# A change to a kernel

A Trainium2 kernel in Tile. Each change is traced through the code before it is run; then its result is given, and at the end why.

## The inputs

From the reference program:

~~~python
D_MODEL = 1024
BATCH = 1
SEQ = 512
DEPTH = 1
DEC_BATCH = 1
DEC_SEQ = 64
PAST_LEN = 1024
CHUNK = 64
D_MIX = D_MODEL
N_HEADS = 8
HEAD_DIM = 64
ATTN_DIM = N_HEADS * HEAD_DIM
IDX_HEADS = 8
IDX_DIM = 64
TOPK_MAX = 256
CONV_DIM = D_MIX - ATTN_DIM
CONV_WIDTH = 31
D_FF = 4 * D_MODEL
Q_BLOCK = CHUNK
EPS = 1e-6
NEG_INF = -1e30
PROJ_SIZES = (ATTN_DIM, ATTN_DIM, ATTN_DIM, IDX_HEADS * IDX_DIM, IDX_DIM, IDX_HEADS, CONV_DIM, CONV_DIM)
PROJ_DIM = int(sum(PROJ_SIZES))
PROJ_SPLITS = tuple(int(v) for v in np.cumsum(PROJ_SIZES)[:-1])
kernel_name = "hybrid_dsa_conformer_stream_step"
_drawn_inputs = setup_inputs
def setup_inputs(seed: int = 0) -> dict:
    key = jax.random.key(seed)
    ks = jax.random.split(key, 24)
    nrm = lambda k, shape, scale: jax.random.normal(k, shape, jnp.float32) * scale
    return {
        "x_prompt": nrm(ks[0], (BATCH, SEQ, D_MODEL), 1.0),
        "x_sample": nrm(ks[1], (DEC_BATCH, DEC_SEQ, D_MODEL), 1.0),
        "c_prompt": nrm(ks[2], (BATCH, D_MODEL), 1.0),
        "c_sample": nrm(ks[3], (DEC_BATCH, D_MODEL), 1.0),
        "cache_k": nrm(ks[4], (DEPTH, DEC_BATCH, PAST_LEN, N_HEADS, HEAD_DIM), 1.0),
        "cache_v": nrm(ks[5], (DEPTH, DEC_BATCH, PAST_LEN, N_HEADS, HEAD_DIM), 1.0),
        "cache_kidx": nrm(ks[6], (DEPTH, DEC_BATCH, PAST_LEN, IDX_DIM), 1.0),
        "state_conv": nrm(ks[7], (DEPTH, DEC_BATCH, CONV_WIDTH - 1, CONV_DIM), 0.5),
        "w_ada": nrm(ks[8], (DEPTH, D_MODEL, 6 * D_MODEL), 0.5 * D_MODEL ** -0.5),
        "b_ada": nrm(ks[9], (DEPTH, 6 * D_MODEL), 0.02),
        "norm1_g": 1.0 + nrm(ks[10], (DEPTH, D_MODEL), 0.02),
        "w_in": nrm(ks[11], (DEPTH, D_MODEL, PROJ_DIM), D_MODEL ** -0.5),
        "conv_w": nrm(ks[12], (DEPTH, CONV_WIDTH, CONV_DIM), CONV_WIDTH ** -0.5),
        "conv_b": nrm(ks[13], (DEPTH, CONV_DIM), 0.02),
        "conv_ln_g": 1.0 + nrm(ks[14], (DEPTH, CONV_DIM), 0.02),
        "conv_ln_b": nrm(ks[15], (DEPTH, CONV_DIM), 0.02),
        "w_out": nrm(ks[16], (DEPTH, D_MIX, D_MODEL), D_MIX ** -0.5),
        "norm2_g": 1.0 + nrm(ks[17], (DEPTH, D_MODEL), 0.02),
        "w_ff1": nrm(ks[18], (DEPTH, D_MODEL, D_FF), D_MODEL ** -0.5),
        "w_ff2": nrm(ks[19], (DEPTH, D_FF, D_MODEL), D_FF ** -0.5),
        "final_g": 1.0 + nrm(ks[20], (D_MODEL,), 0.02),
    }
def setup_inputs(seed=0):
    import zlib
    import numpy as np
    out = dict(_drawn_inputs(seed))
    spreads = {}
    factors = {'cache_k': 3.119,
     'norm1_g': 2.803,
     'conv_b': 8.0,
     'conv_ln_g': 26.945,
     'conv_ln_b': 25.196,
     'norm2_g': 6.245,
     'final_g': 8.379}
    for name, (base, spread) in spreads.items():
        noise = np.random.default_rng([zlib.crc32(name.encode()), seed]).standard_normal(out[name].shape)
        drawn = base * np.exp(spread * noise) if base else spread * noise
        out[name] = __import__('jax').numpy.asarray(drawn.astype(out[name].dtype))
    for name, factor in factors.items():
        out[name] = (out[name] * factor).astype(out[name].dtype)
    return out
~~~

## The kernel

This version passes the check below. Parts that the changes do not touch are left out, as marked.

~~~python
from contextlib import ExitStack
import concourse.bass as bass
import concourse.tile as tile
from concourse import mybir
from concourse._compat import with_exitstack
FT = mybir.dt.float32
FR = mybir.dt.float32r
BF = mybir.dt.bfloat16
I32 = mybir.dt.int32
AF = mybir.ActivationFunctionType
OP = mybir.AluOpType
AX = mybir.AxisListType
D = 1024
NK = 8
SEQ, SAMP = 512, 64
TOK = SEQ + SAMP
HALF = TOK // 2
JS = (slice(0, HALF), slice(HALF, TOK))
LS = (slice(0, 320), slice(320, TOK))
LT = ((0, 128), (128, 128), (256, 64), (320, 128), (448, 128))
SEGS = (((0, HALF, 0),), ((0, SEQ - HALF, 0), (SEQ - HALF, HALF, 1)))
PAST = 1024
KEYS = PAST + SAMP
KH = KEYS // 2
CH = ((0, 512), (512, 1024), (1024, KEYS))
NKEY = (128, 256, 384, 512)
TOPS = 256
FF = 4096
NP_ = 4
KP = FF // 128 // NP_
W = 31
ADA = 10
VEC, PEC = (0, 3), (1, 2)
P = dict(PRW=30, TPE=5, CS0=43, KYW=5, TAP=2, T0=20, IDX=2, TKS=12, ATT=4, SMP=6, MOD=21, CPW=15, MODL=6, S0=4, KEYW=5, TAPW=8, SCW=14, MODW=20, QIW=6, CSW=16, TKW=9, TK2=2, TKP=2, ATW=6, SMW=6, TT=3, CN1=8, CN2=21, CN3=8, RT=3, CNW=17)
HALO = W - 1
UW = HALO + SEQ + HALO + SAMP
CW = UW - HALO
CT = CW // 3
RW = CT + 28
EPS = 1e-6
NEG = -1e30
SENT = -3e38
FMAX = 3.4028234663852886e38
BIG = 1e33
SLOPES = [2.0 ** -(h + 1) for h in range(8)]
C_Q, C_K, C_V, C_QI, C_KI, C_GA, C_GB = 0, 512, 1024, 1536, 2048, 2120, 2632
WI_SCALE = 0.3535533845424652 * 0.125
SH1, SC1, G1, SH2, SC2, G2 = range(6)
R_B, R_G1, R_G2, R_CB, R_LG, R_LB, R_N = 0, 48, 56, 64, 68, 72, 76
A, B, S = slice(0, 64), slice(64, 128), slice(SEQ, TOK)
def f(ap):
    return ap.bitcast(FT)
def pump(g, n):
    for _ in range(n):
        next(g, None)
def chain(*gs):
    for g in gs:
        yield from g
@with_exitstack
def step_kernel(ctx: ExitStack, tc: tile.TileContext, io):
    nc = tc.nc
    act, dve, pool, pe = nc.scalar, nc.vector, nc.gpsimd, nc.tensor
    def new_pool(stack, name, bufs=1):
        return stack.enter_context(tc.tile_pool(name=name, bufs=bufs, reuse_waits="tile"))
    cst = new_pool(ctx, "cst")
    wgt = new_pool(ctx, "wgt", 2)
    med = new_pool(ctx, "med", 8)
    sml = new_pool(ctx, "sml", 8)
    big = new_pool(ctx, "big", 13)
    ps = ctx.enter_context(tc.tile_pool(name="ps", bufs=1, space=bass.MemoryType.PSUM))
    def mt(shape, dt, name, tag="m", bufs=2):
        return med.tile(shape, dt, name=name, tag=tag, bufs=bufs)
    def bank(tag, bufs):
        return ps.tile([128, 512], FT, name="ps_" + tag, tag=tag, bufs=bufs)
    def p_acc():
        return bank("acc", 3)
    def p_lg():
        return bank("lg", 2)
    def p_tp():
        return bank("tp", 2)
    def p_av():
        return bank("av", 1)
    def copy_to(eng, out, in_, scale=None):
        if eng is act:
            act.activation(out, in_, AF.Copy, scale=1.0 if scale is None else scale)
        elif eng is pool:
            pool.tensor_scalar(out, in_, 1.0, 1.0, op0=OP.mult, op1=OP.mult)
        elif scale is None:
            eng.tensor_copy(out, in_)
        else:
            eng.tensor_scalar(out, in_, scale, None, op0=OP.mult)
    def sub(eng, out, a, b):
        eng.tensor_tensor(out, a, b, op=OP.subtract)
    x_p, x_s = io["x_prompt"][0], io["x_sample"][0]
    w_ada, w_in, w_out = io["w_ada"][0], io["w_in"][0], io["w_out"][0]
    w_ff1, w_ff2 = io["w_ff1"][0], io["w_ff2"][0]
    def xtile(i):
        return (x_p[128 * i:128 * i + 128], 128) if i < 4 else (x_s, SAMP)
    start = ExitStack()
    stp = new_pool(start, "start")
    rows = stp.tile([128, 128], FT, name="rows")
    crow = stp.tile([16, 128], FT, name="crow")
# ... lines 103 to 107 left out
    for i in range(5):
        src, n = xtile(i)
        t = stp.tile([128, D], FT, name=f"xtok{i}")
# ... lines 111 to 115 left out
    BLOCKS = ((0, 2), (2, 2), (4, 2), (6, 1), (7, 1))
    def load_block(b):
        f0, nf = BLOCKS[b]
        tiles = []
        for v in range(2):
            for kh in range(2):
                t = stp.tile([128, 4, 256], FT, name="ada", tag="ada", bufs=ADA)[:, :, :128 * nf]
                c0 = 1024 * v + 128 * f0
                nc.sync.dma_start(t, w_ada[512 * kh:512 * kh + 512, c0:c0 + 128 * nf].rearrange("(k p) c -> p k c", p=128))
                tiles.append(t)
        return tiles
    wraw = {}
    def load_w(name, src, r0, c0, n=128):
        raw = wgt.tile([128, NK, 128], FT, name="wraw", tag="wraw", bufs=3)
        nc.sync.dma_start(raw[:, :, :n], src[r0:r0 + 1024, c0:c0 + n].rearrange("(k p) c -> p k c", p=128))
        wraw[name] = (raw, n)
    def split_w(name, hi=None, lo=None, eng=pool):
        raw, n = wraw.pop(name)
        if hi is None:
            hi = wgt.tile([128, NK, 128], FR, name="whi", tag="whi", bufs=2)
            lo = wgt.tile([128, NK, 128], FR, name="wlo", tag="wlo", bufs=2)
        copy_to(act, hi[:, :, :n], raw[:, :, :n])
        sub(eng, lo[:, :, :n], raw[:, :, :n], f(hi[:, :, :n]))
        return hi, lo, n
    small = stp.tile([128, 2, 512], FT, name="small")
# ... lines 141 to 156 left out
    ident = cst.tile([128, 128], FT, name="ident")
    par = cst.tile([128, 128], FT, name="par")
    ones = cst.tile([128, 128], FT, name="ones")
    onec = cst.tile([128, 128], FT, name="onec")
    eps = cst.tile([128, 1], FT, name="eps")
    jp = stp.tile([128, 128], FT, name="jp")
# ... lines 163 to 172 left out
    cs = cst.tile([128, NK, 32], FT, name="cs")
    pool.memset(cs, 0.0)
    cols = cst.tile([128, 128], FT, name="cols")
    def columns():
        t = p_tp()
        pe.transpose(t[:, :16], crow, ident[:16, :16])
        for s in range(2):
            act.activation(cs[:, :, s], t[:, 8 * s:8 * s + 8], AF.Silu)
        t = p_tp()
        pe.transpose(t[:, :R_N], rows[:R_N, :], ident[:R_N, :R_N])
        copy_to(dve, cols[:, :R_N], t[:, :R_N])
    mod = cst.tile([128, 6, 2, 8], FT, name="mod")
    sel = cst.tile([128, 2, 2], FT, name="sel")
    iv = ident.rearrange("p (v h x) -> p v h x", h=2, x=32)
    dve.tensor_tensor(sel, iv[:, :, 0, 0:2], iv[:, :, 1, 0:2], op=OP.add)
    def mod_steps(g, f0, nf, operand):
# ... lines 189 to 200 left out
        for c in range(nf):
            pe.matmul(t[:, 4 * c:4 * c + 4], lhsT=m[:, 128 * c:128 * c + 128], rhs=sel, start=True, stop=True)
        r = slice(f0, f0 + nf)
        src = t[:, :4 * nf].rearrange("p (c v s) -> p v s c", v=2, s=2)
        def both(c0):
            return cols[:, None, c0:c0 + nf].to_broadcast([128, 2, nf])
        for v in range(2):
            dve.tensor_tensor(mod[:, 2 * g + v, :, r], src[:, v], both(R_B + 16 * g + 8 * v + f0), op=OP.add)
        if g != 1:
            o = mod[:, SC1 if g == 0 else SC2, :, r]
            dve.scalar_tensor_tensor(o, o, 1.0, both((R_G1 if g == 0 else R_G2) + f0), op0=OP.add, op1=OP.mult)
    ssq = cst.tile([128, 8], FT, name="ssq")
    hat = stp.tile([128, NK, TOK], FT, name="hat")
    def rms(i):
        t, n = xt[i]
        junk = mt([128, D], BF, "junk")
        r = ssq[:n, i:i + 1]
        act.activation(junk[:n], t[:n], AF.Square, accum_out=r)
        act.activation(r, r, AF.Sqrt, bias=eps[:n], scale=1.0 / D)
        dve.reciprocal(r, r)
        dve.tensor_scalar(t[:n], t[:n], r, None, op0=OP.mult)
    def turn_in(i):
        t, n = xt[i]
        for b in range(2):
            p = p_lg() if b else p_acc()
            for c in range(4):
                k = 4 * b + c
                pe.transpose(p[:, n * c:n * c + n], t[:n, 128 * k:128 * k + 128], ident[:n, :n])
            copy_to(act if b else dve, hat[:, 4 * b:4 * b + 4, 128 * i:128 * i + n],
                    p[:, :4 * n].rearrange("p (k c) -> p k c", k=4))
    hT = []
    def modulate(k):
        h = big.tile([128, 2, TOK], FR, name="h", tag="b")
        full = mt([128, TOK], FT, "hfull")
        for s, r in ((0, slice(0, SEQ)), (1, S)):
            a, b = mod[:, SC1, s, k:k + 1], mod[:, SH1, s, k:k + 1]
            act.activation(h[:, 0, r], hat[:, k, r], AF.Identity, scale=a, bias=b)
            dve.tensor_scalar(full[:, r], hat[:, k, r], a, b, op0=OP.mult, op1=OP.add)
        sub(dve, h[:, 1, :], full, f(h[:, 0, :]))
        hT.append(h)
    def mm3(out, w, src, cs_, first, last):
        hi, lo = w
        pe.matmul(out, lhsT=hi, rhs=src[:, 0, cs_], start=first, stop=False)
        pe.matmul(out, lhsT=hi, rhs=src[:, 1, cs_], start=False, stop=False)
        pe.matmul(out, lhsT=lo, rhs=src[:, 0, cs_], start=False, stop=last)
    behind = [None]
    raws, ready, side, flags = [], [], [], set()
    def w_cols(c0):
        return w_in[:, c0:c0 + 128].rearrange("(k p) c -> p k c", p=128)
    def w_rows(hf, mm):
        return w_out[512 * hf:512 * hf + 512, 256 * mm:256 * mm + 256].rearrange("(k p) c -> p k c", p=128)
    def f_rows(src, r0, c0):
        return src[r0:r0 + 1024, c0:c0 + 128].rearrange("(k p) c -> p k c", p=128)
    order = [w_cols(C_QI + 128 * p) for p in range(4)]
    for c in (1, 2, 3):
        order += [w_cols(C_GB + 128 * c), w_cols(C_GA + 128 * c)]
    for p in range(4):
        order += [w_cols(c0 + 128 * p) for c0 in (C_V, C_K, C_Q)]
    order += [w_rows(hf, mm) for hf in (1, 0) for mm in range(4)]
    for part in range(NP_):
        order += [f_rows(w_ff1, 0, 128 * (KP * part + m)) for m in range(KP)]
        order += [f_rows(w_ff2, 128 * KP * part, 128 * m) for m in range(NK)]
    stay = []
    def fetch():
        if order:
            raw = wgt.tile([128, 1024], FT, name="wraw", tag="wraw", bufs=3)
            src = order.pop(0)
            nc.sync.dma_start(raw.rearrange("p (k c) -> p k c", k=src.shape[1]), src)
            raws.append(raw)
    def split():
        if raws:
            raw = raws.pop(0)
            hi, lo = stay.pop(0)() if len(stay) > len(raws) + len(order) else [
                wgt.tile([128, 1024], FR, name=nm, tag=nm, bufs=2) for nm in ("whi", "wlo")]
            for c in (slice(0, 512), slice(512, 1024)):
                copy_to(act, hi[:, c], raw[:, c])
                behind[0] = pool.tensor_tensor(lo[:, c], raw[:, c], f(hi[:, c]), op=OP.subtract).ins
            ready.append((hi, lo))
    def take():
        fetch()
        w = ready.pop(0)
        split()
        return w
    def spawn(g, wait=1):
        side.append([wait, g])
    def tick():
        for e in list(side):
            e[0] -= 1
            if e[0] <= 0:
                try:
                    e[0] = next(e[1]) or 1
                except StopIteration:
                    side.remove(e)
    def until(cond):
        while not cond():
            tick()
    def mtile(evac):
        hi, lo = take()
        for j in range(2):
            t = p_acc()
            for k in range(NK):
                c = slice(128 * k, 128 * k + 128)
                mm3(t[:, :HALF], (hi[:, c], lo[:, c]), hT[k], JS[j], k == 0, k == NK - 1)
                tick()
            evac(j, t[:, :HALF], JS[j])
    def evac_stack(dst, scale):
        def go(j, p, cs_):
            copy_to(act, dst[A, 0, cs_], p[A], scale)
            copy_to(act, dst[B, 1, cs_], p[B], scale)
            for o, s, hi in ((dst[B, 0, cs_], A, dst[A, 0, cs_]), (dst[A, 1, cs_], B, dst[B, 1, cs_])):
                if scale is None:
                    sub(dve, o, p[s], f(hi))
                else:
                    dve.scalar_tensor_tensor(o, p[s], scale, f(hi), op0=OP.mult, op1=OP.subtract)
        return go
    kiw = mt([128, TOK], FT, "kiw")
    kip = big.tile([128, 2, TOK], FR, name="kip", tag="b")
    def evac_ki(j, p, cs_):
        copy_to(dve, kiw[:72, cs_], p[:72])
        copy_to(act, kip[A, 0, cs_], p[A])
        copy_to(act, kip[B, 0, cs_], p[A])
        sub(dve, kip[A, 1, cs_], p[A], f(kip[A, 0, cs_]))
        sub(dve, kip[B, 1, cs_], p[A], f(kip[A, 0, cs_]))
    banks = []
    fw = {}
    def first_w(m, eng):
        hl = [stp.tile([128, NK, 128], FR, name=f"fw{m}{z}") for z in range(2)]
        fw[m] = split_w(("ki", "gb0", "ga0")[m], *hl, eng=eng)
    def front(b):
        f0, nf = BLOCKS[b]
        g = mod_steps(0, f0, nf, lambda v, kh, kk: ada[b][2 * v + kh][:, kk, :])
        next(g)
        yield
        pump(g, 1)
        for k in range(f0, f0 + nf):
            modulate(k)
            yield
    def products(k, *ms):
        h = hT[k]
        for i in ((0, 1), (2,)):
            for m in ms:
                hi, lo, n = fw[m]
                for j in range(2):
                    t = banks[2 * m + j][:n, :HALF]
                    for z in i:
                        w, x = ((hi, 0), (lo, 0), (hi, 1))[z]
                        pe.matmul(t, lhsT=w[:, k, :n], rhs=h[:, x, JS[j]], start=k + z == 0, stop=k == NK - 1 and z == 2)
    cw = cst.tile([128, 4, W], FT, name="cw")
    us = cst.tile([128, 4, 32], FT, name="us")
    wcol = cst.tile([128, 128], FT, name="wcol")
    i4 = cst.tile([128, 32], FT, name="i4")
# ... lines 352 to 372 left out
    for i in range(5):
# ... lines 374 to 377 left out
        turn_in(i)
    def step(*todo):
        if not banks:
            banks.extend([p_acc(), p_acc(), p_acc(), p_lg(), p_lg(), p_av()])
        for e in todo:
            if isinstance(e, int):
                next(fr[e])
            else:
                products(*e)
# ... lines 387 to 400 left out
    ckr = big.tile([128, 8, 2, 64], FT, name="ckr", tag="b")
# ... lines 402 to 413 left out
    drm = mid.enter_context(tc.tile_pool(name="drm", bufs=1, space=bass.MemoryType.DRAM))
    def dt_(shape, dt, name):
        return mdp.tile(shape, dt, name=name, tag="d", bufs=7)
    def conv_pe(c):
# ... lines 418 to 420 left out
        ud = drm.tile([128, UW + 4], FT, name="ud", tag="ud", bufs=2)
# ... lines 422 to 440 left out
    yc = [mdp.tile([128, CW], FT, name=f"yc{c}") for c in range(4)]
    def glu_evac(c):
        u[c] = mdp.tile([128, UW + 4], FT, name="u", tag="u", bufs=4)
# ... lines 444 to 448 left out
        def evac_gb(j, p, cs_):
            act.activation(sig[:, cs_], p, AF.Sigmoid)
        def evac_ga(j, p, cs_):
            for a, b, s in SEGS[j]:
                o = HALO + HALF * j + a + HALO * s
                dve.tensor_tensor(u[c][:, o:o + b - a], p[:, a:b], sig[:, HALF * j + a:HALF * j + b], op=OP.mult)
        return evac_gb, evac_ga
    def conv_state(c):
        t = p_tp()
        for s, o in enumerate((SEQ, SEQ + HALO + SAMP)):
            pe.transpose(t[:HALO, 128 * s:128 * s + 128], u[c][:, o:o + HALO], ident)
        m = mt([128, 2, 128], FT, "cso")
        copy_to(act, m[:HALO], t[:HALO, :256].rearrange("p (s x) -> p s x", s=2))
        for s, nm in enumerate(("conv_prompt", "conv_sample")):
            nc.sync.dma_start(io[nm][0, 0][:, 128 * c:128 * c + 128], m[:HALO, s])
        yield
    def glu(c):
        evac_gb, evac_ga = glu_evac(c)
        mtile(evac_gb)
        mtile(evac_ga)
        spawn(conv_state(c), P["CSW"])
        flags.add(("glu", c))
    def conv_taps(c):
        for j in range(W):
            src, w = u[c][:, j:j + CW], cw[:, c, j:j + 1]
            if j == 0:
                dve.tensor_scalar(yc[c], src, w, cols[:, R_CB + c:R_CB + c + 1], op0=OP.mult, op1=OP.add)
            else:
                dve.scalar_tensor_tensor(yc[c], src, w, yc[c], op0=OP.mult, op1=OP.add)
            yield
# ... lines 479 to 482 left out
    qi = [big.tile([128, 2, TOK], FR, name="qi", tag="b") for _ in range(4)]
    diag = mdp.tile([128, 12, 128], FR, name="diag")
    kiwt = mdp.tile([128, 5, 72], FT, name="kiwt")
    wsc = mdp.tile([128, 4, 8], FT, name="wsc")
    wss = mdp.tile([128, 4], FT, name="wss")
    kic = [dt_([128, 1024], FR, "kic") for _ in range(2)]
    score = [None] + [mdp.tile([128, 512], FT, name="score", tag="pT", bufs=4)[:, :NKEY[i]] for i in (1, 2, 3)]
    dm = [mdp.tile([128, NKEY[i]], FR, name=f"dm{i}") for i in range(4)]
# ... lines 491 to 514 left out
    def bump():
        qdone[0] += 1
        yield
    def scores():
        qis = dt_([128, 4, 2, SAMP], FR, "qis")
        sacc = dt_([128, KEYS], FT, "sacc")
        sful.append(big.tile([128, KH], FT, name="sful", tag="b"))
# ... lines 522 to 551 left out
        def total():
            for a, b, bank_ in ((0, 512, p_lg), (512, KH, p_tp)):
                t = bank_()
                for s in range(2):
                    pe.matmul(t[64 * s:64 * s + 64, :b - a], lhsT=par[:, :64], rhs=sacc[:, KH * s + a:KH * s + b], start=True,
                              stop=True, tile_position=(0, 64 * s), skip_group_check=True)
                copy_to(act, sful[0][:, a:b], t[:, :b - a])
                yield 2
            spawn(topk_sample(sful[0]), 1)
# ... lines 561 to 573 left out
    def distance(i):
        n = NKEY[i]
        d = mdp.tile([128, 512], FT, name="dist", tag="pr", bufs=2)[:, :n]
        with tc.issue_after(behind[0]):
            pool.iota(d, pattern=[[-1, n]], base=128 * i, channel_multiplier=1, allow_small_or_imprecise_dtypes=True)
        act.activation(d, d, AF.Abs)
        return d
    last = [None]
    def topk_prompt():
        def steps(*ts):
            m8 = [sml.tile([128, 8], FT, name="m8", tag="m8") for _ in ts]
            for m, i in zip(m8, ts):
                dve.max(m, score[i])
            for m, i in zip(m8, ts):
                last[0] = dve.match_replace(score[i], m, score[i], SENT).ins
        def penalty(i):
            n = NKEY[i]
            pen = mt([128, 512], FT, "pen")
            dve.tensor_scalar(pen[:, :n], score[i], SENT, BIG, op0=OP.not_equal, op1=OP.mult)
            last[0] = dve.tensor_tensor(dm[i], pen[:, :n], distance(i), op=OP.add).ins
            flags.add(("dm", i))
# ... lines 595 to 604 left out
    bits = mdp.tile([128, 16, 3], I32, name="bits")
    low = [29, 27, 25, 24] + list(range(22, -1, -2))
    dms = []
    def topk_sample(sful):
        sg = mdp.tile([128, 24], FT, name="sg")
# ... lines 610 to 613 left out
        dms.append(big.tile([128, KEYS], FR, name="dms", tag="b"))
        gc = mdp.tile([128, 2, KH], BF, name="gc", tag="sp", bufs=1)
        eq, cum = gc[:, 0], gc[:, 1].bitcast(mybir.dt.int16)
        def swap(dst, src):
            for o, i in ((A, B), (B, A)):
                dve.tensor_scalar(dst[o], src[i], -1.0, None, op0=OP.mult)
        def count(thr, op):
            dve.tensor_scalar(cum, sful, thr, 0.0, op0=op, op1=OP.add, accum_out=cnt)
            swap(oth, cnt)
            sub(dve, cnt, cnt, oth)
# ... lines 624 to 668 left out
    qbd = mdp.tile([128, 4, 2, 128], FR, name="qbd")
    ksn = mdp.tile([128, 4, 2, SAMP], FR, name="ksn")
    vsn = mdp.tile([SAMP, 512], FT, name="vsn")
    st = {}
    def qkv(p):
# ... lines 674 to 676 left out
        def evac_q(j, t, cs_):
            n = HALF if j == 0 else SEQ - HALF
            r = slice(HALF * j, HALF * j + n)
            for s, (own, oth) in enumerate(((A, B), (B, A))):
                copy_to(act, qd[s][own, 0, r], t[own, :n], 0.125)
                copy_to(act, qd[s][oth, 0, r], t[own, :n], 0.125)
                dve.scalar_tensor_tensor(qd[s][own, 1, r], t[own, :n], 0.125, f(qd[s][own, 0, r]), op0=OP.mult, op1=OP.subtract)
                copy_to(act, qd[s][oth, 1, r], f(qd[s][own, 1, r]))
                if j:
                    o = qbd[own, p, :, 64 * s:64 * s + 64]
                    copy_to(act, o[:, 0], t[own, n:HALF], 0.125)
                    dve.scalar_tensor_tensor(o[:, 1], t[own, n:HALF], 0.125, f(o[:, 0]), op0=OP.mult, op1=OP.subtract)
        def evac_k(j, t, cs_):
            n = HALF if j == 0 else SEQ - HALF
            r = slice(HALF * j, HALF * j + n)
            copy_to(act, kst[A, 0, r], t[A, :n])
            copy_to(act, kst[B, 1, r], t[B, :n])
            sub(dve, kst[B, 0, r], t[A, :n], f(kst[A, 0, r]))
            sub(dve, kst[A, 1, r], t[B, :n], f(kst[B, 1, r]))
            if j:
                copy_to(act, ksn[:, p, 0], t[:, n:HALF])
                sub(dve, ksn[:, p, 1], t[:, n:HALF], f(ksn[:, p, 0]))
            copy_to(act, kv[:, 0, cs_], t)
        def evac_v(j, t, cs_):
            copy_to(act, kv[:, 1, cs_], t)
        def tokens(z):
# ... lines 703 to 705 left out
            m = mdp.tile([128, 4, 128], FT, name="kvtok", tag="kv", bufs=2) if z else mt([128, 4, 128], FT, "ktok")
# ... lines 707 to 729 left out
    def attn_prompt(p):
# ... lines 731 to 734 left out
        mixT[p] = big.tile([128, 2, TOK], FR, name="mix", tag="b")
        units = [(i, s) for i in range(4) for s in range(2)]
        prob, probT = {}, {}
        def logits(x):
# ... lines 739 to 744 left out
            prob[x] = pt = mdp.tile([128, 512], FT, name="prob", tag="pr", bufs=2)
            m = sml.tile([128, 4], FT, name="mx", tag="mx")
# ... lines 747 to 750 left out
        def turn(x):
            i, s = units[x]
            pt, t = prob.pop(x), p_tp()
            for c in range(i + 1):
                pe.transpose(t[:, 128 * c:128 * c + 128], pt[:, 128 * c:128 * c + 128], ident)
            probT[x] = mdp.tile([128, 512], FT, name="probT", tag="pT", bufs=4)
            copy_to(act, probT[x][:, :NKEY[i]], t[:, :NKEY[i]])
        def values(i):
            av = p_av()
            pts = [probT.pop(2 * i + s) for s in range(2)]
            for c in range(i + 1):
                for s in range(2):
                    pe.matmul(av[64 * s:64 * s + 64, :128], lhsT=vt[:, c, 64 * s:64 * s + 64],
                              rhs=pts[s][:, 128 * c:128 * c + 128], start=c == 0, stop=c == i, tile_position=(0, 64 * s),
                              skip_group_check=True)
            r = slice(128 * i, 128 * i + 128)
            copy_to(act, mixT[p][:, 0, r], av[:, :128])
            sub(dve, mixT[p][:, 1, r], av[:, :128], f(mixT[p][:, 0, r]))
# ... lines 769 to 779 left out
    def attn_sample(p):
        def load(nm, c):
            t = mdp.tile([128, 4, 128], FT, name="ct", tag="ct", bufs=2)
            src = io[nm][0, 0].rearrange("(i p) h d -> p i (h d)", p=128)
            nc.sync.dma_start(t, src[:, 4 * c:4 * c + 4, 128 * p:128 * p + 128])
            return t
# ... lines 786 to 789 left out
        pt = mdp.tile([128, KEYS], FT, name="sprob", tag="sp", bufs=1)
        m = sml.tile([128, 8], FT, name="mx", tag="mx")
        kk = {2: ksn[:, p]}
        def kturn(c):
            t = p_tp()
            for i in range(4):
                pe.transpose(t[:, 128 * i:128 * i + 128], ck[c][:, i], ident)
            kk[c] = mdp.tile([128, 2, 512], FR, name="kT", tag="kT", bufs=1)
            copy_to(act, kk[c][:, 0], t)
            sub(dve, kk[c][:, 1], t, f(kk[c][:, 0]))
        def logits(c):
            a, b = CH[c]
            n = b - a
            t = p_lg()
            k = kk.pop(c)
            for x, (ql, kl) in enumerate(((0, 0), (0, 1), (1, 0))):
                pe.matmul(t[:, :n], lhsT=qbd[:, p, ql], rhs=k[:, kl], start=x == 0, stop=False)
            pe.matmul(t[:, :n], lhsT=diag[:, 8 + p, :], rhs=dms[0][:, a:b], start=False, stop=True)
            copy_to(act, pt[:, a:b], t[:, :n])
            dve.tensor_reduce(m[:, c:c + 1], t[:, :n], axis=AX.X, op=OP.max)
# ... lines 810 to 818 left out
        act.activation(pt, pt, AF.Exp, bias=m[:, 3:4], accum_out=m[:, 4:5])
# ... lines 820 to 823 left out
        for b, (a, e) in enumerate(CH):
# ... lines 825 to 829 left out
            pT = mdp.tile([128, 512], FT, name="sprobT", tag="pT", bufs=4)
# ... lines 831 to 844 left out
    def mod_rest():
        def load(g, fb):
            tl = []
            for v in range(2):
                t = mdp.tile([128, NK, 128], FT, name="ada2", tag="ada2", bufs=2)
                c0 = 2048 * g + 1024 * v + 128 * fb
                nc.sync.dma_start(t, w_ada[:, c0:c0 + 128].rearrange("(k p) c -> p k c", p=128))
                tl.append(t)
            return tl
        todo = [(g, fb) for g in (1, 2) for fb in range(8)]
# ... lines 855 to 862 left out
    def spread(acc, scale, dst, dg):
        t = p_tp()
        pe.matmul(t[:, 0:5], lhsT=ones, rhs=ones[:, 0:5], start=True, stop=True)
        for i in range(5):
            n = 128 if i < 4 else SAMP
            pe.matmul(t[:n, i:i + 1], lhsT=acc[:, 128 * i:128 * i + n], rhs=ones[:, 0:1], start=True, stop=True)
        r = sml.tile([128, 8], FT, name="rs", tag="rs", bufs=2)[:, :5]
        act.activation(r, t[:, :5], AF.Sqrt, bias=eps, scale=scale)
        dve.reciprocal(r, r)
        dgv = dg.rearrange("p (i c) -> p i c", i=5)
        dve.tensor_tensor(dgv, ident[:, None, :].to_broadcast([128, 5, 128]), r[:, :, None].to_broadcast([128, 5, 128]), op=OP.mult)
        yield P["CN3"]
        ta, tb = p_tp(), p_tp()
        pe.matmul(ta, lhsT=ones, rhs=dg[:, :SEQ], start=True, stop=True)
        pe.matmul(tb[:, :SAMP], lhsT=ones, rhs=dg[:, SEQ:TOK], start=True, stop=True)
        copy_to(act, dst[:, :SEQ], ta)
        copy_to(act, dst[:, S], tb[:, :SAMP])
        yield
    mixC = []
    def conv_norm():
        while "taps" not in flags:
            yield
        sm = mdp.tile([128, UW + 4], FT, name="csum", tag="u", bufs=4)
# ... lines 886 to 889 left out
        YR = ((0, SEQ, 0), (SEQ, TOK, SEQ + HALO))
# ... lines 891 to 893 left out
        s2 = mdp.tile([128, UW + 4], FT, name="csq", tag="u", bufs=4)
# ... lines 895 to 908 left out
    def mix_conv():
        for c in range(4):
            m = big.tile([128, 2, TOK], FR, name="mixc", tag="b")
            copy_to(act, m[:, 0], yc[c][:, :TOK])
            sub(dve, m[:, 1], yc[c][:, :TOK], f(m[:, 0]))
            mixC.append(m)
    x1 = []
    def residual_in():
        for _ in range(4):
            x1.append(big.tile([128, 2, TOK], FT, name="x1", tag="b"))
        todo = [(b, i) for b in range(2) for i in range(5)]
        xs = []
        def load():
            if todo:
                b, i = todo.pop(0)
                src, n = xtile(i)
                t = dt_([128, 512], FT, "xre")
                nc.sync.dma_start(t[:n], src[:, 512 * b:512 * b + 512])
                xs.append((t, n))
# ... lines 928 to 941 left out
    def residual(t, r, m, g):
        xm = x1[m // 2][:, m % 2]
        for s, a, b in ((0, r.start, min(r.stop, SEQ)), (1, max(r.start, SEQ), r.stop)):
            if a < b:
                dve.scalar_tensor_tensor(xm[:, a:b], t[:, a - r.start:b - r.start], mod[:, g, s, m:m + 1], xm[:, a:b],
                                         op0=OP.mult, op1=OP.add)
    def out_half(src, done):
        late = []
        for mm in range(4):
# ... lines 951 to 965 left out
    def prepare():
# ... lines 967 to 977 left out
        for p in range(4):
            for s in range(2):
                r = slice(64 * s, 64 * s + 64)
                pool.tensor_scalar(diag[r, 8 + p, :], ident[r], -SLOPES[2 * p + s], 1.0, op0=OP.mult, op1=OP.mult)
        yield
    def samples():
        for p in range(4):
            yield from attn_sample(p)
    def convs_pe():
        for c in PEC:
            while "scores" not in flags or ("glu", c) not in flags:
                yield
            yield 8
            yield from conv_pe(c)
    def convs():
        taps = [conv_taps(c) for c in range(4)]
        yield P["S0"]
        for _ in range(P["T0"]):
            next(taps[0])
            yield P["TPE"]
        while "prompt" not in flags:
            yield
        for c in VEC:
            for _ in range(W - P["T0"] if c == 0 else W):
                with tc.issue_after(last[0]):
                    next(taps[c])
                yield P["TAP"]
        flags.add("taps")
    with tc.manual_schedule(engines={mybir.EngineType.PE}):
# ... lines 1007 to 1023 left out
        for p in range(4):
            qkv(p)
        until(lambda: "norm" in flags)
        mix_conv()
        spawn(residual_in())
        out_half(mixC, lambda m, j: None)
        until(lambda: not side)
    mid.close()
    late = ctx.enter_context(ExitStack())
    ffp = new_pool(late, "ff")
    def ft_(shape, dt, name):
        return ffp.tile(shape, dt, name=name, tag="d", bufs=21)
    mlp = ExitStack()
    mlp.enter_context(tc.manual_schedule(engines={mybir.EngineType.PE, mybir.EngineType.Activation, mybir.EngineType.DVE,
                                                  mybir.EngineType.Pool}))
    act.activation(ssq[:, 7:8], eps, AF.Sqrt)
    s2 = ft_([128, TOK], FT, "s2x")
    h2 = [ft_([128, 2, TOK + 2], FR, "h2") for _ in range(NK)]
    for m, h in enumerate(h2):
        copy_to(act, h[:, 0, TOK:], mod[:, SH2, :, m])
    for m, h in enumerate(h2):
        sub(dve, h[:, 1, TOK:], mod[:, SH2, :, m], f(h[:, 0, TOK:]))
    owed = []
    def settle():
        while owed:
            owed.pop(0)()
    def norm2(m, j):
        xm, h, r = x1[m // 2][:, m % 2], h2[m], JS[j]
        settle()
        q = p_tp()[:, :HALF]
        segs = [(slice(HALF * j + o, HALF * j + e), mod[:, SC2, s, m:m + 1]) for o, e, s in SEGS[j]]
        for c, a in segs:
            act.activation(h[:, 0, c], xm[:, c], AF.Copy, scale=a)
        act.activation(q, xm[:, r], AF.Square)
        def rest():
            for c, a in segs:
                dve.scalar_tensor_tensor(h[:, 1, c], xm[:, c], a, f(h[:, 0, c]), op0=OP.mult, op1=OP.subtract)
            if m == 0:
                copy_to(dve, s2[:, r], q)
            else:
                dve.tensor_tensor(s2[:, r], q, s2[:, r], op=OP.add)
        owed.append(rest)
    out_half(mixT, norm2)
    settle()
    rbc = ft_([128, TOK], FT, "rbc")
    dg = ft_([128, 640], FT, "dg2")
    turns = [0]
    def p_ff():
        turns[0] += 1
        return (p_av, p_lg, p_lg, p_acc, p_acc, p_acc)[turns[0] % 6]()
    def weight():
        return [w.rearrange("p (k c) -> p k c", k=NK) for w in take()]
    def group(t, w, src, r, ks):
        for k in ks:
            mm3(t, (w[0][:, k], w[1][:, k]), src[k], r, k == 0, k == NK - 1)
    FRONT, LAST = range(NK - 1), range(NK - 1, NK)
    JX = (slice(0, HALF), slice(HALF, TOK + 2))
    def ff1(ts, parts=(range(NK),)):
        w = weight()
        for ks in parts:
            for j in (1, 0):
                if j not in ts:
                    ts[j] = p_ff()[:, :HALF + 2 * j]
                group(ts[j], w, h2, JX[j], ks)
            yield
    def ff1_evac(ts):
        a = ft_([128, 2, TOK], FR, "a")
        z = mt([128, TOK], FT, "z")
        bs = sml.tile([128, 2], FT, name="bs", tag="bs")
        copy_to(dve, bs, ts[1][:, HALF:HALF + 2])
        def half(j):
            r, q = JS[j], ts[j][:, :HALF]
            dve.tensor_tensor(z[:, r], q, rbc[:, r], op=OP.mult)
            settle()
            for o, e, s in SEGS[j]:
                y = z[:, HALF * j + o:HALF * j + e]
                act.activation(y, y, AF.Relu, bias=bs[:, s:s + 1])
            act.activation(q, z[:, r], AF.Square)
            def rest():
                copy_to(dve, a[:, 0, r], q)
                sub(dve, a[:, 1, r], q, f(a[:, 0, r]))
            owed.append(rest)
        half(1)
        half(0)
        return a
    def first_layer(part):
        a_ = []
        if part == 0:
            t0, t1 = {}, {}
            g = ff1(t0, (FRONT, LAST))
            scales = spread(s2, 1.0 / D, rbc, dg)
            next(g)
            pump(scales, 1)
            pump(g, 2)
            pump(ff1(t1), 2)
            pump(scales, 2)
            a_ += [ff1_evac(t0), ff1_evac(t1)]
        while len(a_) < KP:
            t = {}
            pump(ff1(t), 2)
            a_.append(ff1_evac(t))
        settle()
        return a_
    def second_layer(ws, ms, a_, rs):
        gs = [(m, r, p_ff()[:, :r.stop - r.start]) for m in ms for r in rs]
        for m, r, t in gs:
            group(t, ws[m], a_, r, FRONT)
        for m, r, t in gs:
            group(t, ws[m], a_, r, LAST)
            residual(t, r, m, G2)
    for part in range(NP_ - 1):
        a_ = first_layer(part)
        for m in range(NK):
            ws = {m: weight()}
            if m == 0:
                second_layer(ws, (m,), a_, JS[::-1])
            else:
                for r in JS:
                    t = p_ff()[:, :HALF]
                    group(t, ws[m], a_, r, range(NK))
                    residual(t, r, m, G2)
    def kept(m):
        if m < 4:
            return [big.tile([128, 1024], FR, name="wl", tag="b") for _ in range(2)]
        return [ft_([128, 1024], FR, "wl") for _ in range(2)]
    stay += [lambda m=m: kept(m) for m in range(NK)]
    a_ = first_layer(NP_ - 1)
    fg = ft_([128, D], FT, "fg")
    g = io["final_g"]
    nc.sync.dma_start(fg, bass.AP(tensor=g.tensor, offset=g.offset, ap=[[0, 128], [1, D]]))
    fs = cst.tile([128, 5, 8], FT, name="fs")
    def final(i, o, n, ks, y, p):
        t = p()
        w = 128 * len(ks)
        for c, k in enumerate(ks):
            pe.transpose(t[:n, 128 * c:128 * c + 128], x1[k // 2][:, k % 2, o:o + n], ident)
        r = slice(128 * ks[0], 128 * ks[0] + w)
        dve.tensor_tensor(y[:n, r], t[:n, :w], fg[:n, r], op=OP.mult)
        junk = mt([128, 512], FT, "junk2")
        act.activation(junk[:n, :w], t[:n, :w], AF.Square, accum_out=fs[:n, i, ks[0] // 2:ks[0] // 2 + 1])
    def finish(i0, i1, ys):
        n = LT[i0][1]
        v = fs[:n, i0:i1]
        dve.tensor_reduce(v[:, :, 4:5], v[:, :, :4], axis=AX.X, op=OP.add)
        act.activation(v[:, :, 5:6], v[:, :, 4:5], AF.Sqrt, bias=eps[:n], scale=1.0 / D)
        dve.reciprocal(v[:, :, 6:7], v[:, :, 5:6])
        for i, y in zip(range(i0, i1), ys):
            o = LT[i][0]
            dve.tensor_scalar(y[:n, :512], y[:n, :512], fs[:n, i, 6:7], None, op0=OP.mult)
            act.activation(y[:n, 512:], y[:n, 512:], AF.Copy, scale=fs[:n, i, 6:7])
            for c in (slice(0, 512), slice(512, D)):
                if o < SEQ:
                    nc.sync.dma_start(io["y_prompt"][0, o:min(o + n, SEQ), c], y[:min(n, SEQ - o), c])
                if o + n > SEQ:
                    nc.sync.dma_start(io["y_sample"][0, :, c], y[SEQ - o:n, c])
    pool.memset(fs, 0.0)
    ws = [weight(), weight()]
    second_layer(ws, (0, 1), a_, LS[:1])
    for m in range(2, NK):
        ws.append(weight())
        t = p_ff()[:, :320]
        group(t, ws[m], a_, LS[0], range(NK))
        residual(t, LS[0], m, G2)
    ys = [big.tile([128, D], FT, name="y", tag="b") for _ in range(2)]
    for m in range(NK):
        t = p_ff()[:, :TOK - 320]
        group(t, ws[m], a_, LS[1], range(NK))
        residual(t, LS[1], m, G2)
        if m < 3:
            o, n = LT[m]
            y = ft_([128, D], FT, "y")
            final(m, o, n, (0, 1, 2, 3), y, p_lg)
            final(m, o, n, (4, 5, 6, 7), y, p_tp)
            finish(m, m + 1, (y,))
        for ks in ((0, 1, 2, 3), (4, 5, 6), (7,)):
            if ks[-1] == m:
                for i, p in ((3, p_lg), (4, p_tp)):
                    final(i, *LT[i], ks, ys[i - 3], p)
    finish(3, 5, ys)
    mlp.close()
_INS = ["x_prompt", "x_sample", "c_prompt", "c_sample", "cache_k", "cache_v", "cache_kidx", "state_conv", "w_ada",
        "b_ada", "norm1_g", "w_in", "conv_w", "conv_b", "conv_ln_g", "conv_ln_b", "w_out", "norm2_g", "w_ff1",
        "w_ff2", "final_g"]
_OUTS = [("y_prompt", (1, 512, 1024)), ("y_sample", (1, 64, 1024)), ("k_prompt", (1, 1, 512, 8, 64)),
# ... lines 1208 to 1210 left out
def kernel(**inputs):
# ... lines 1212 to 1216 left out
    for name in _INS:
# ... lines 1218 to 1221 left out
        io[name] = nc.dram_tensor(name, a.shape, mybir.dt.from_np(a.dtype), kind="ExternalInput").ap()
    for name, shape in _OUTS:
        io[name] = nc.dram_tensor(name, shape, FT, kind="ExternalOutput").ap()
    with tile.TileContext(nc) as tc:
        step_kernel(tc, io)
    r = run_bass_kernel_spmd(nc, [arrays], core_ids=[0])
    return tuple(r.results[0][name] for name, _ in _OUTS)
~~~

## The check

Each version is built for the chip and then run in the instruction-level simulator with its race detector on. The run must end, and the outputs must be finite and agree with the reference within bounds. A version can fail by a data race, a semaphore race, a deadlock, NaN or inf, wrong values, a read of memory that it has not written, or a refusal by the build. The simulator fills memory that was never written with NaN and refuses most reads of bytes that still belong to an earlier tile. Tile gives a tile its slot at its first write; tiles of one tag take their slots in the order in which the code first writes them, while other ready work may be reordered; a deadlock over slots is found when the kernel is built.

## Change 1, to the kernel above

~~~diff
--- before.py
+++ after.py
@@ -261,9 +261,9 @@
         order += [f_rows(w_ff1, 0, 128 * (KP * part + m)) for m in range(KP)]
         order += [f_rows(w_ff2, 128 * KP * part, 128 * m) for m in range(NK)]
     stay = []
-    def fetch():
+    def fetch(home=None):
         if order:
-            raw = wgt.tile([128, 1024], FT, name="wraw", tag="wraw", bufs=3)
+            raw = home() if home else wgt.tile([128, 1024], FT, name="wraw", tag="wraw", bufs=3)
             src = order.pop(0)
             nc.sync.dma_start(raw.rearrange("p (k c) -> p k c", k=src.shape[1]), src)
             raws.append(raw)
@@ -1032,7 +1032,7 @@
     late = ctx.enter_context(ExitStack())
     ffp = new_pool(late, "ff")
     def ft_(shape, dt, name):
-        return ffp.tile(shape, dt, name=name, tag="d", bufs=21)
+        return ffp.tile(shape, dt, name=name, tag="d", bufs=23)
     mlp = ExitStack()
     mlp.enter_context(tc.manual_schedule(engines={mybir.EngineType.PE, mybir.EngineType.Activation, mybir.EngineType.DVE,
                                                   mybir.EngineType.Pool}))
@@ -1106,22 +1106,161 @@
         half(1)
         half(0)
         return a
-    def first_layer(part):
-        a_ = []
-        if part == 0:
-            t0, t1 = {}, {}
-            g = ff1(t0, (FRONT, LAST))
-            scales = spread(s2, 1.0 / D, rbc, dg)
-            next(g)
-            pump(scales, 1)
-            pump(g, 2)
-            pump(ff1(t1), 2)
-            pump(scales, 2)
-            a_ += [ff1_evac(t0), ff1_evac(t1)]
+    full = [None] * 4
+    OPS = ("11", "12", "22", "s1", "s2", "s3", "s4")
+    ops = {}
+    def normalize(i):
+        full[i] = ft_([128, 2, TOK], FT, "full")
+        for z in range(2):
+            m, y = i + 4 * z, full[i][:, z]
+            dve.tensor_tensor(y, x1[m // 2][:, m % 2], rbc, op=OP.mult)
+            for r, s in ((slice(0, SEQ), 0), (S, 1)):
+                act.activation(y[:, r], y[:, r], AF.Identity, scale=mod[:, SC2, s, m:m + 1], bias=mod[:, SH2, s, m:m + 1])
+    def operands():
+        for n, o in enumerate(OPS):
+            ops[o] = [big.tile([128, 2, TOK], FR, name="op", tag="b") if 2 * n + e < 9 else ft_([128, 2, TOK], FR, "op")
+                      for e in range(2)]
+        for i in range(4):
+            a11, a21 = full[i][:, 0, JS[0]], full[i][:, 0, JS[1]]
+            a12, a22 = full[i][:, 1, JS[0]], full[i][:, 1, JS[1]]
+            t = ft_([128, 4, HALF], FT, "sums")
+            c = slice(HALF * (i % 2), HALF * (i % 2) + HALF)
+            def put(o, src):
+                x = ops[o][i // 2]
+                copy_to(act, x[:, 0, c], src)
+                sub(dve, x[:, 1, c], src, f(x[:, 0, c]))
+            dve.tensor_tensor(t[:, 0], a21, a22, op=OP.add)
+            sub(dve, a21, a11, a21)
+            sub(dve, t[:, 1], t[:, 0], a11)
+            sub(dve, t[:, 2], a12, t[:, 1])
+            yield
+            put("11", a11)
+            put("12", a12)
+            yield
+            put("22", a22)
+            put("s3", a21)
+            yield
+            put("s1", t[:, 0])
+            put("s2", t[:, 1])
+            put("s4", t[:, 2])
+            yield
+    pairs, blocks = {}, {}
+    def sums(q, n):
+        if n == 0:
+            pairs[q] = raws.pop(0), raws.pop(0), ft_([128, 2, 512], FT, "wsum")
+        b0, b1, t = pairs[q]
+        b11, b21, b12, b22 = b0[:, :512], b0[:, 512:], b1[:, :512], b1[:, 512:]
+        out, x, y = ((t[:, 0], b12, b11), (t[:, 1], b22, t[:, 0]), (b12, b22, b12), (b21, b21, t[:, 1]))[n]
+        sub(dve, out, x, y)
+    def block(g):
+        q, b = g // 7, g % 7
+        b0, b1, t = pairs[q]
+        src = (b0[:, :512], t[:, 1], b0[:, 512:], b1[:, :512], t[:, 0], b0[:, 512:], b1[:, 512:])[b]
+        nm = ("whi", "wlo")[g % 2]
+        w = blocks[g] = wgt.tile([128, 1024], FR, name=nm, tag=nm, bufs=2).rearrange("p (z c) -> p z c", z=2)
+        copy_to(act, w[:, 0], src)
+        return lambda eng: sub(eng, w[:, 1], src, f(w[:, 0]))
+    MOVING = ("11", "s2", "12", "s3", "s1", "22", "s4")
+    def early(n):
+        if n == 0:
+            sums(0, 0)
+            sums(0, 1)
+            for g in range(2):
+                block(g)(dve)
+        else:
+            sums(0, 2)
+    def made(q, a, r):
+        act.activation(q, q, AF.Relu)
+        act.activation(q, q, AF.Square)
+        copy_to(act, a[:, 0, r], q)
+        owed.append(lambda: sub(dve, a[:, 1, r], q, f(a[:, 0, r])))
+    def fast_layer():
+        a_ = [None] * KP
+        end = 7 * (KP // 2)
+        for g in range(end + 1):
+            q, s = g // 7, g % 7
+            if g < end:
+                if s in (0, 1, 4):
+                    bank_ = p_ff()[:, :HALF]
+                    if s == 0:
+                        old, bk = (bk if q else None), {}
+                    bk["abxxc"[s]] = bank_
+                t = bk["ababcbc"[s]]
+                w, x = blocks.pop(g), ops[MOVING[s]]
+                for k in range(4):
+                    c = slice(128 * k, 128 * k + 128)
+                    r = slice(HALF * (k % 2), HALF * (k % 2) + HALF)
+                    for n, (z, y) in enumerate(((0, 0), (0, 1), (1, 0))):
+                        pe.matmul(t, lhsT=w[:, z, c], rhs=x[k // 2][:, y, r], start=s in (0, 1, 4) and k + n == 0,
+                                  stop=k == 3 and n == 2, skip_group_check=True)
+            todo = [block(h) for h in ((2, 3) if g == 0 else (g + 3,)) if h < end]
+            settle()
+            if s == 0 and g:
+                dve.tensor_tensor(old["c"], old["c"], old["u2"], op=OP.add)
+                made(old["c"], a_[2 * q - 1], JS[0])
+            if g == end:
+                break
+            if s == 1:
+                bk["y"] = mt([128, 2, HALF], FT, "y3")
+                copy_to(act, bk["y"][:, 0], bk["a"])
+                sums(q, 3)
+            if s == 2:
+                bk["u2"] = mt([128, 2, HALF], FT, "u2")[:, 0]
+                dve.tensor_tensor(bk["u2"], bk["b"], bk["y"][:, 0], op=OP.add)
+            if s == 3:
+                a_[2 * q] = ft_([128, 2, TOK], FR, "a")
+                made(bk["a"], a_[2 * q], JS[0])
+            if s == 4:
+                dve.tensor_tensor(bk["y"][:, 1], bk["b"], bk["y"][:, 0], op=OP.add)
+            if s == 5:
+                a_[2 * q + 1] = ft_([128, 2, TOK], FR, "a")
+                bk["d"] = p_ff()[:, :HALF]
+                dve.tensor_tensor(bk["d"], bk["c"], bk["y"][:, 1], op=OP.add)
+                made(bk["d"], a_[2 * q + 1], JS[1])
+            if s == 6:
+                dve.tensor_tensor(bk["b"], bk["b"], bk["y"][:, 0], op=OP.add)
+                made(bk["b"], a_[2 * q], JS[1])
+            for w in todo:
+                w(dve if s in (0, 2, 5) and w is todo[0] else pool)
+            if q + 1 < KP // 2 and s in (3, 4, 6):
+                sums(q + 1, {3: 0, 4: 1, 6: 2}[s])
+            if s == 4:
+                fetch()
+                if q < KP // 2 - 2:
+                    fetch(spare)
+            if q == KP // 2 - 1 and s == 5:
+                split()
+        settle()
+        return a_
+    def spare():
+        return ft_([128, 1024], FT, "wraw2")
+    def weight2(m):
+        if m < NK - 2:
+            return weight()
+        fetch()
+        fetch(spare)
+        w = ready.pop(0)
+        if m == NK - 2:
+            split()
+        else:
+            early(0)
+        return [v.rearrange("p (k c) -> p k c", k=NK) for v in w]
+    def first_layer():
+        t0, t1 = {}, {}
+        g = ff1(t0, (FRONT, LAST))
+        scales = spread(s2, 1.0 / D, rbc, dg)
+        next(g)
+        pump(scales, 1)
+        pump(g, 2)
+        pump(ff1(t1), 2)
+        pump(scales, 2)
+        a_ = [ff1_evac(t0), ff1_evac(t1)]
         while len(a_) < KP:
             t = {}
             pump(ff1(t), 2)
             a_.append(ff1_evac(t))
+            if len(a_) in (4, 5, 6, 7):
+                normalize(len(a_) - 4)
         settle()
         return a_
     def second_layer(ws, ms, a_, rs):
@@ -1132,22 +1271,28 @@
             group(t, ws[m], a_, r, LAST)
             residual(t, r, m, G2)
     for part in range(NP_ - 1):
-        a_ = first_layer(part)
+        a_ = fast_layer() if part else first_layer()
+        prep = iter(()) if part else operands()
         for m in range(NK):
-            ws = {m: weight()}
+            ws = {m: weight2(m)}
             if m == 0:
                 second_layer(ws, (m,), a_, JS[::-1])
+                pump(prep, 1)
             else:
                 for r in JS:
                     t = p_ff()[:, :HALF]
                     group(t, ws[m], a_, r, range(NK))
                     residual(t, r, m, G2)
+                    pump(prep, 1)
+                    if m == NK - 1 and r is JS[0]:
+                        early(1)
+        pump(prep, 1)
     def kept(m):
-        if m < 4:
+        if m >= 4:
             return [big.tile([128, 1024], FR, name="wl", tag="b") for _ in range(2)]
         return [ft_([128, 1024], FR, "wl") for _ in range(2)]
     stay += [lambda m=m: kept(m) for m in range(NK)]
-    a_ = first_layer(NP_ - 1)
+    a_ = fast_layer()
     fg = ft_([128, D], FT, "fg")
     g = io["final_g"]
     nc.sync.dma_start(fg, bass.AP(tensor=g.tensor, offset=g.offset, ap=[[0, 128], [1, D]]))
@@ -1184,7 +1329,7 @@
         t = p_ff()[:, :320]
         group(t, ws[m], a_, LS[0], range(NK))
         residual(t, LS[0], m, G2)
-    ys = [big.tile([128, D], FT, name="y", tag="b") for _ in range(2)]
+    ys = [ft_([128, D], FT, "y") for _ in range(2)]
     for m in range(NK):
         t = p_ff()[:, :TOK - 320]
         group(t, ws[m], a_, LS[1], range(NK))
~~~

### Trace

1. The hunks, in order.
 - `fetch(home=None)`: a raw weight tile may come from `home()` instead of the `wraw` tag of 3.
 - `ft_`: tag "d" goes from 21 to 23 slots.
 - `first_layer` loses its part argument. New are `normalize`, `operands`, `sums`, `block`, `early`, `made`, `fast_layer`, `spare` and `weight2`, a seven-product block scheme for ff1 in parts 1 to 3. They use tags "b", "d", "whi", "wlo" and "m" (through `mt`, 2 slots) and the six `p_ff` banks.
 - The part loop calls `fast_layer() if part else first_layer()`, pumps `operands`, and calls `early(1)`.
 - `kept`: `m >= 4` now goes to "b" and the rest to "d". `ys` moves from "b" to "d".

2. Space. A "d" slot is 2·578·4 = 4,624 B, padded to 4,640, so 23 slots take 106,720. The "b" tag is 13·4,608 = 59,904, `wgt` is 7·4,096 = 28,672, `med` is 2·2,304 + 2,048 = 6,656, and `sml` is under 1,000. The printed `cst` tiles come to about 5,900. The total is near 208,700 B. The Trainium skill's SBUF page gives about 208 KiB usable (212,992 B), which leaves about 4 KB. The printed tiles fit.

3. Algebra. With A as tokens by k and B as k by columns, `operands` forms S1 = A21+A22, S3 = A11−A21 (written over `a21` after S1 has read it), S2 = S1−A11 and S4 = A12−S2. `sums` forms T1 = B12−B11, T2 = B22−T1, T3 = B22−B12 in place, and −T4 = B21−T2 in place. Paired with `MOVING`, the products are P1, P6, P2, P7, P5, −P4, P3. Bank a gets P1+P2. Bank b gets P6+P7−P4, and `y[:, 0]` = P1 is added. Bank d is P5 plus U3. Bank c gets P5+P3 plus `u2` = P1+P6. Those are the four quadrants of the product, so the scheme is right for a middle pair.

4. Are in-place sums made before an old reader? B21 is read by block 2, whose low half is emitted at g=0 for the first pair and at s=6 of the previous pair afterwards. `sums(q, 3)` comes at s=1 and block 5 at s=2. T3 exists through `early(1)` or through `sums(q+1, 2)` at s=6, before block 3 at s=0. Closed.

5. Does the weight queue line up? The initial fetches are in left-out lines, so take one raw and one ready as the state between takes. In part 0, m=6 leaves two raws (ff1 columns 0, 1). m=7 makes four, and `early(0)` pops two. In the fast layer, q=0 pops 2 and 3 and fetches 4 and 5; q=1 pops 4 and 5 and fetches 6 and 7; q=2 pops 6 and 7 and fetches f0; q=3 fetches f1, and `split()` at s=5 prepares f0. One raw and one ready remain, so the count closes on itself. For `stay` in part 3, that split finds 8 > 1+6 and takes `kept(0)`.

6. `operands` yields four times for each of four i, 16 in all. The pumps are 1 at m=0, 14 over m=1..7 and 1 after, which is 16. All operands are written before `fast_layer` reads them.

7. Slots of "d" and "b". In part 0: eight `h2`, `rbc`, eight `a` and four `full` make 21 once `s2` and `dg` are done. At the end: eight `a`, eight kept, `fg`, three `y` and two `ys` make 22 of 23. In "b", four `x1` and nine operands make exactly 13, and later four `x1` and eight kept make 12. These hold.

8. Banks. Each pair takes four of the six rotating `p_ff` banks. c of pair q+1 takes the turn position of a of pair q, whose last read is the `settle` at s=4 of pair q, seven products earlier. Accumulation restarts with `start=s in (0, 1, 4)` only on fresh banks, and ScalarE or VectorE reads do not alter the written bits, as the skill's PSUM page says. Closed for the middle trips.

9. The last trip. `for g in range(end + 1)` with `end = 28` gives g=28, q=4, s=0. The only assignment to `old` is `old, bk = (bk if q else None), {}`, and it sits under `if g < end`. At g=7, `old` is pair 0; at g=14, pair 1; at g=21, pair 2. At g=28 the guard is false, so `old` is still pair 2's dictionary, while `bk` is pair 3's. Does the next line use it?
 `if s == 0 and g: dve.tensor_tensor(old["c"], old["c"], old["u2"], op=OP.add)` runs at g=28 on pair 2's bank c and pair 2's `u2`, then `made(old["c"], a_[2 * q - 1], JS[0])` writes `a_[7]`. Pair 3's P5+P3 and `u2` are never combined, so the values of `a_[7]` in the first half would be wrong.

10. What does that late read do to slots? `u2` and `y3` both come from `mt` with its default `tag="m", bufs=2`. A tile is released only after all its accessors, and pair 2's `u2` now has an accessor at g=28.
 - g=21: `u2` of pair 2 is read, but it is not released because g=28 reads it again. `y3` of pair 2 was last read at g=20 (s=6), so one slot is free.
 - g=22 (s=1): `bk["y"] = mt(...)` for pair 3 is written by `copy_to(act, bk["y"][:, 0], bk["a"])` and takes the free slot.
 - g=23 (s=2): `bk["u2"] = mt(...)` for pair 3 is written by `dve.tensor_tensor(bk["u2"], bk["b"], bk["y"][:, 0], op=OP.add)` and needs a third slot.
 The two holders are pair 3's `y3`, last read at g=27 by `dve.tensor_tensor(bk["b"], bk["b"], bk["y"][:, 0], op=OP.add)`, and pair 2's `u2`, last read at g=28. Both of those reads are VectorE instructions after the g=23 write.

11. Could the order bend to escape? `mlp.enter_context(tc.manual_schedule(...))` names PE, Activation, DVE and Pool, so VectorE keeps code order. Besides, pair 3's `y3` is also read by the very instruction that needs the slot, so it cannot be released first. Pair 2's `u2` at g=28 could only move ahead by breaking the code order of VectorE. The write waits for a release that stands behind it on its own engine.

12. Do earlier pairs escape? For pairs 0 and 1, `u2` is last read at s=0 of the next pair, before the next `y3` at s=1, so two slots suffice. Only the final pair of each fast layer is caught, first in part 1.

13. Weighing. The stale `old` would give wrong values if the kernel ran, but the same late read holds a slot of "m" and leaves none for pair 3's `u2`. That cycle is fixed by code order and slot count, with no schedule to avoid it, and a slot deadlock is found when the kernel is built. It therefore comes before any value is compared. The forecast is a deadlock, with wrong values the next candidate.

Verdict before the run: it deadlocks (chance of passing: 3 in 100).

### Result

The version deadlocked.

~~~text
DeadlockException: Deadlock detected!
Tile wraw_7371 (needed by I-7372, InstDMACopy from kernel.py::268) is waiting for a slot of tag 'wraw' (without tag= or offset=, a tile's tag is its name) of pool 'wgt' (bufs=3); all of that tag's slots are held by wraw_7042, wraw_7186, wraw_7322.
Tile u2_7285 (needed by I-7286, InstTensorTensor from kernel.py::1209) is waiting for a slot of tag 'm' of pool 'med' (bufs=2); all of that tag's slots are held by u2_7143, y3_7267.
If the tiles on a line above must be live at the same time, raise bufs= for their tag or give some of them another tag.
  line 1370, in kernel: with tile.TileContext(nc) as tc:
~~~

## Trying a fix

Steps 9 and 10 found this fault. `u2_7285` (line 1209) is pair 3's `u2`; the holders of "m" are `u2_7143`, pair 2's, and `y3_7267`, pair 3's. The `wraw_7372` line is likely downstream. `old` must advance at g=28 too, outside `if g < end`.

~~~diff
--- before.py
+++ after.py
@@ -1180,9 +1180,9 @@
         for g in range(end + 1):
             q, s = g // 7, g % 7
+            if s == 0:
+                old, bk = (bk if q else None), {}
             if g < end:
                 if s in (0, 1, 4):
                     bank_ = p_ff()[:, :HALF]
-                    if s == 0:
-                        old, bk = (bk if q else None), {}
                     bk["abxxc"[s]] = bank_
                 t = bk["ababcbc"[s]]
~~~

At g=28 `old` becomes pair 3's dictionary, so pair 2's `u2` is last read at g=21 and two "m" slots suffice; `a_[7]` gets its own sums. No tile is added. Raw weights c6, f0 and f1 fit three `wraw` slots once block 26 has read c6. "d" stays within 23 by count. What remains is left-out lines and the rounding of the seven-product scheme, which no run has yet compared with the reference. Chance of passing: 80 in 100.

The patched version passed the check.

The pass confirms that advancing `old` on the last trip removes the slot deadlock, and that the values for `a_[7]` agree within bounds; the patched version was not run on a chip. The patch cures the fault, adds no tile, and gives up nothing of the change. Where the try writes `wraw_7372`, the tile is `wraw_7371`; 7372 is the number of the copy that needs it. The try's sentence on raw weights is also off: c6, f0 and f1 fit three `wraw` slots in any case, and it is the next raw tile, fetched for the second layer, that needs the slot of c6 once block 26 has read it. In the failing version the VectorE read of block 26 comes at g=23, behind the blocked write of `u2`, so the `wraw` line of the message follows from the "m" line. The printed code shows no second place to mend.

## Why change 1 failed

The rule that decides: a tile keeps its slot until the last of all its accessors, and `bufs=2` gives "m" two slots, so a read that names an old tile by mistake costs a slot as well as the value. It comes from the code and the message. Before the change no tile of "m" in the feed-forward layers was read from a later trip through a carried name: `ff1_evac` made its own `z` on each call, and its reads of `z` were all within that call.

On a chip. The build stops while the instructions are being ordered, so no program exists and nothing reaches a chip.

The trace in hindsight. The forecast in the trace was right. Steps 9 and 10 decided it. Step 5 took "one raw and one ready" as the state between takes, since the initial fetches are left out, and step 11 took it that `manual_schedule` keeps VectorE in code order; the message fits the second, and the pass of the patched version with the weight queue unchanged fits the first. The wrong values named in step 9 were never computed, since the failing version was not built. The pass also settles the doubts on space, banks and the "d" and "b" slots for the build and the simulator.

To carry over. When a loop gains a drain trip after its last real one, check that every carried name is still advanced on that trip; a stale one reads the wrong data and also lengthens a tile's life, so recount the tag's slots with that late reader.
